# A change to a kernel

A Trainium2 kernel in Tile. Each change is traced through the code before it is run; then its result is given, and at the end why.

## The inputs

From the reference program:

~~~python
D_MODEL = 1024
BATCH = 1
SEQ = 1024
DEPTH = 2
N_MIXERS = 2
N_A_LAYERS = (DEPTH + 1) // 2
N_B_LAYERS = DEPTH // 2
RMS_EPS = 1e-6
LRU_WIDTH = D_MODEL
LRU_HEADS = 4
LRU_BLOCK = LRU_WIDTH // LRU_HEADS
CONV_WIDTH = 4
LRU_C = 8.0
RWKV_HEAD = 64
RWKV_HEADS = D_MODEL // RWKV_HEAD
DECAY_LORA = 64
AAA_LORA = 64
GATE_LORA = 128
RWKV_GN_EPS = 64e-5
MEM_LEN = 256
MEM_HEADS = 4
MEM_HEAD_DIM = D_MODEL // MEM_HEADS
D_FF = 4 * D_MODEL
kernel_name = "hybrid_rglru_rwkv7_memxattn"
~~~

The reference program's inputs, by name, type and shape:

~~~text
x: float32 [1, 1024, 1024]
mem: float32 [1, 256, 1024]
ln_gains: float32 [2, 6, 1024]
mem_norm: float32 [1024]
a_conv_w: float32 [1, 4, 1024]
a_conv_b: float32 [1, 1024]
a_w_in: float32 [1, 1024, 2048]
a_b_in: float32 [1, 2048]
a_gate_w: float32 [1, 2, 4, 256, 256]
a_gate_b: float32 [1, 2, 4, 256]
a_lambda: float32 [1, 1024]
a_w_out: float32 [1, 1024, 1024]
a_b_out: float32 [1, 1024]
b_mu: float32 [1, 6, 1024]
b_w_rkv: float32 [1, 3, 1024, 1024]
b_w0: float32 [1, 1024]
b_w1: float32 [1, 1024, 64]
b_w2: float32 [1, 64, 1024]
b_a0: float32 [1, 1024]
b_a1: float32 [1, 1024, 64]
b_a2: float32 [1, 64, 1024]
b_g1: float32 [1, 1024, 128]
b_g2: float32 [1, 128, 1024]
b_k_k: float32 [1, 1024]
b_k_a: float32 [1, 1024]
b_r_k: float32 [1, 16, 64]
b_gn_g: float32 [1, 1024]
b_gn_b: float32 [1, 1024]
b_w_o: float32 [1, 1024, 1024]
c_w_q: float32 [2, 1024, 1024]
c_w_kv: float32 [2, 1024, 2048]
c_w_o: float32 [2, 1024, 1024]
m_w_up: float32 [2, 1024, 4096]
m_w_down: float32 [2, 4096, 1024]
~~~

## The kernel

This version passes the check below. Parts that the changes do not touch are left out, as marked.

~~~python
from contextlib import ExitStack
import concourse.bass as bass
import concourse.tile as tile
from concourse import mybir
from concourse.masks import make_identity
F32 = mybir.dt.float32
F32R = mybir.dt.float32r
AF = mybir.ActivationFunctionType
ALU = mybir.AluOpType
AX = mybir.AxisListType
# ... lines 11 to 22 stand in the diff
class Nothing:
    def __getattr__(self, name):
        return self
    def __getitem__(self, key):
        return self
    def __call__(self, *a, **k):
        return self
    def __iter__(self):
        return iter([self, self])
class Net:
    def __init__(self, ctx, tc, I, plan=None):
# ... lines 34 to 40 stand in the diff
        self.n = 0
        if self.rec:
            self.tc = self.nc = self.ctx = Nothing()
            ctx = tc = Nothing()
        else:
            self.tc, self.nc, self.ctx = tc, tc.nc, ctx
        self.cpool = ctx.enter_context(tc.tile_pool(name="cp", bufs=1))
        self.up = ctx.enter_context(tc.tile_pool(name="up", bufs=1))
        self.zp = ctx.enter_context(tc.tile_pool(name="zp", bufs=1))
        self.sp = ctx.enter_context(tc.tile_pool(name="sp", bufs=24))
        self.pstack = None
        self.psum_layout(4, 0)
# ... lines 53 to 59 left out
        self.mem = [self.unit() for _ in range(2)]
        for i, t in enumerate(self.mem):
# ... lines 62 to 71 left out
    def unit(self, dt=F32, tag="u"):
        return self.up.tile([128, 1024], dt, name=self.nm(tag), tag=tag, bufs=BUFS[tag])
    def half_big(self, shape, dt=F32):
        return self.zp.tile([128] + shape, dt, name=self.nm("z"), tag="z", bufs=2)
    def big(self, shape=(8, 512)):
        return [self.half_big(list(shape)) for _ in range(2)]
    def small(self, n=4):
        return self.sp.tile([128, 4], F32, name=self.nm("s"), tag="s")[:, :n]
    def psum_layout(self, two, one):
        if self.rec:
            self.pp = self.pq = Nothing()
            return
        if self.pstack is not None:
            self.pstack.close()
        self.pstack = self.ctx.enter_context(ExitStack())
        pool = lambda n, b: self.pstack.enter_context(self.tc.tile_pool(name=self.nm(n), bufs=b, space=PSUM))
        self.pp = pool("pp", two) if two else None
        self.pq = pool("pq", one) if one else None
    def psum(self):
        return self.pp.tile([128, 1024], F32, name=self.nm("p"), tag="p")
    def bank(self):
        return self.pq.tile([128, 512], F32, name=self.nm("q"), tag="q")
    def dram(self, shape, dt=F32):
        n = self.nm("d")
        return self.dp.tile(shape, dt, name=n, tag=n)
    def cols(self):
        nc, I = self.nc, self.I
        self.col_rows = rows = []
# ... lines 100 to 102 left out
        def add(name, ap, n):
            nonlocal pos
            rows.append((ap.rearrange("a (k p) -> (a k) p", p=128), pos, n * 8))
            self.coli[name] = pos
            pos += n * 8
# ... lines 108 to 123 left out
    def cols_fill(self, queue, upto):
# ... lines 125 to 132 left out
        p = self.part()
# ... lines 134 to 144 left out
        return t
    def split(self, src, h=None, l=None, view=None, eng=None):
        h = self.unit(F32R) if h is None else h
        l = self.unit(F32R) if l is None else l
        hv, lv = (h, l) if view is None else (view(h), view(l))
        self.nc.scalar.copy(hv, src)
        (eng or self.nc.vector).tensor_tensor(lv, src, hv, ALU.subtract)
        return h, l
    def load(self, desc):
# ... lines 154 to 168 stand in the diff
                f = (2 * desc[2] + i) * 128
                dma(t.rearrange("p (k f) -> p k f", f=128), w[:, f:f + 128].rearrange("(k p) f -> p k f", p=128))
            return two
        raw = self.unit()
        if kind == "f":
            dma(raw.rearrange("p (k f) -> p k f", f=128), w.rearrange("(k p) f -> p k f", p=128))
        elif kind == "k":
            n = 128 // len(w)
            for i, r in enumerate(w):
                dma(raw[i * n:i * n + n], r)
        elif kind == "g":
            for g in range(2):
                dma(raw[:, g * 512:g * 512 + 512].rearrange("p (k j) -> p k j", k=2),
                    w[g].rearrange("(k p) j -> p k j", p=128))
        elif kind == "v":
            dma(raw.rearrange("p (k f) -> p k f", f=256), w.rearrange("(k p) f -> p k f", p=128))
        return raw
# ... lines 186 to 192 stand in the diff
        while self.within(i, self.loaded, self.depth + self.ahead):
            self.raws[self.loaded] = self.load(self.plan[self.loaded])
            self.loaded += 1
            self.advance(i)
# ... lines 197 to 203 stand in the diff
            raw = self.raws.pop(j)
            kind = self.plan[j][0]
# ... lines 206 to 220 stand in the diff
        return self.take(("k", rows if isinstance(rows, list) else [rows]))
    def mm3(self, o, a, b, first, last, **kw):
        ah, al = a
        bh, bl = b
        mm = self.nc.tensor.matmul
        mm(o, ah, bh, start=first, stop=False, **kw)
        mm(o, ah, bl, start=False, stop=False, **kw)
        mm(o, al, bh, start=False, stop=last, **kw)
    def rstd(self, src, junk, n=D, eps=EPS, ss=None):
        nc = self.nc
        if ss is None:
            ss = self.small(1)
            nc.scalar.activation(junk, src, AF.Square, accum_out=ss)
# ... lines 234 to 243 left out
    def half(self, n=512, tiles=None):
        m = 1024 // n
        c = KT // m
        tiles = [self.unit(F32R) for _ in range(2 * c)] if tiles is None else tiles
        h, l = tiles[:c], tiles[c:]
        at = lambda t, k: t[k // m][:, (k % m) * n:(k % m) * n + n]
        return [(at(h, k), at(l, k)) for k in range(KT)]
    def transpose_in(self, xs, g, raw=None, dst=None):
        nc = self.nc
        n = 128 * len(xs)
# ... lines 254 to 261 stand in the diff
            h, l = dst[k]
            nc.scalar.activation(h, o, AF.Copy, scale=gc)
            if raw is not None:
                nc.scalar.activation(raw(k), o, AF.Copy, scale=gc)
                nc.gpsimd.tensor_tensor(l, raw(k), h, ALU.subtract)
            else:
                nc.vector.scalar_tensor_tensor(l, o, gc, h, ALU.mult, ALU.subtract)
        return dst
    def combine_in(self, xs, hf, g, B):
        nc = self.nc
        raw = B.setdefault("raw", {})
# ... lines 273 to 281 stand in the diff
        def parts(name, ts, big=False):
            if big:
                z = self.half_big([4, 1024], F32R)
                st = [z[:, i, :] for i in range(4)]
            else:
                st = [self.unit(F32R) for _ in range(4)]
            for i, t in enumerate(ts):
                self.split(t, st[i], st[2 + i])
            at = lambda o, k: st[o + k // 2][:, (k % 2) * 512:(k % 2) * 512 + 512]
            B[name] = [(at(0, k), at(2, k)) for k in range(4)]
        r = lambda h, j: [raw[h, 2 * j + i] for i in range(2)]
        if hf == 0:
            parts("b11", r(0, 0), True)
            parts("b21", r(0, 1), True)
            return
        b11, b21, b12, b22 = r(0, 0), r(0, 1), r(1, 0), r(1, 1)
        for i in range(2):
            nc.vector.tensor_sub(b11[i], b12[i], b11[i])
            nc.gpsimd.tensor_tensor(b12[i], b22[i], b12[i], ALU.subtract)
        t1, t3 = b11, b12
        parts("t1", t1)
        t2 = [self.unit() for _ in range(2)]
        for i in range(2):
            nc.vector.tensor_sub(t2[i], b22[i], t1[i])
            nc.gpsimd.tensor_tensor(b21[i], b21[i], t2[i], ALU.subtract)
        parts("t2", t2)
        parts("t3", t3)
        parts("b22", b22)
        parts("t4", b21)
        del B["raw"]
    def combine_w(self, two, first):
        nc = self.nc
        f0, f1 = two
        a, b = slice(0, 512), slice(512, 1024)
        s, t = self.unit(), self.unit()
        sub = lambda o, x, y: nc.gpsimd.tensor_tensor(o, x, y, ALU.subtract)
        nc.gpsimd.tensor_tensor(s[:, a], f1[:, a], f1[:, b], ALU.add)
        sub(s[:, b], s[:, a], f0[:, a])
        sub(t[:, a], f0[:, a], f1[:, a])
        sub(t[:, b], f0[:, b], s[:, b])
        sh, sl = self.split(s)
        th, tl = self.split(t)
        u = self.unit(F32R)
        self.split(f1[:, b], u[:, a], u[:, b])
        h, l = first
# ... lines 327 to 350 stand in the diff
            ks = slice(k * 128, k * 128 + 128)
            self.mm3(o, (h[:, ks], l[:, ks]), b[k], first and k == 0, last and k == 3, skip_group_check=True)
    def cphase(self, w, n, B, func, evac, ahead=2):
        nc = self.nc
        a, b = slice(0, 512), slice(512, 1024)
        st = {}
# ... lines 357 to 363 stand in the diff
            self.product(z, (h[:, b], l[:, b]), B["b21"], True, True)
            nc.vector.tensor_add(c0[:, a], c0[:, a], z)
            st[i] = x, c0, c1, two, first
        def finish(i):
            x, c0, c1, two, first = st[i]
            st[i] = x, [], c0, c1, self.combine_w(two, first)
        def p6(x, y, c0, c1, A):
# ... lines 371 to 377 stand in the diff
            self.product(x, A["s3"], B["t3"], False, False)
            nc.vector.tensor_add(c1[:, b], c1[:, b], x)
        def p3(x, y, c0, c1, A):
            self.product(y[0], A["s4"], B["b22"], False, True)
            nc.vector.tensor_add(c0[:, b], c0[:, b], y[0])
        def p4(x, y, c0, c1, A):
            self.product(x, A["a22"], B["t4"], False, True)
            nc.scalar.activation(c1[:, a], x, func)
        def end(i):
            c0, c1 = st.pop(i)[2:4]
            nc.scalar.activation(c0, c0, func)
            nc.scalar.activation(c1[:, b], c1[:, b], func)
            behind.append(evac(i, c0, c1))
        behind = []
# ... lines 392 to 414 stand in the diff
            ws = [self.wf(w, f) for f in pair]
            ps = [self.psum() for _ in pair]
            for hf in range(2):
                for (wh, wl), p in zip(ws, ps):
                    for k in range(KT):
                        ks = slice(k * 128, k * 128 + 128)
                        s = slice(hf * 512, hf * 512 + 512)
                        self.mm3(p[:, s], (wh[:, ks], wl[:, ks]), x[hf][k],
                                 k == 0, k == KT - 1)
                        if hf and self.between:
                            self.between.pop(0)()
                self.catch_up()
            for f, p in zip(pair, ps):
                evac(f, p)
    def tile_of(self, z):
        return lambda tt: z[tt // 4][:, :, (tt % 4) * 128:(tt % 4) * 128 + 128]
    def tphase(self, rows, z, post):
        zs = {}
        def zsplit(tt):
            if tt < 8:
                zs[tt] = self.split(z(tt), view=lambda t: t.rearrange("p (k t) -> p k t", t=128))
        zsplit(0)
        ws = [self.wk(r) for r in rows]
        zsplit(1)
        for tt in range(8):
            zsplit(tt + 2)
            zh, zl = zs.pop(tt)
            p = self.psum()
            for k in range(KT):
                ks = slice(k * 128, k * 128 + 128)
                wh, wl = ws[k]
                for n in range(2):
                    s = slice(n * 512, n * 512 + 512)
                    self.mm3(p[:, s], (zh[:, ks], zl[:, ks]), (wh[:, s], wl[:, s]), k == 0, k == KT - 1)
            post(tt, p)
    def catch_up(self):
        while self.later:
            self.later.pop(0)()
    def tail(self, grow, xsrc, xdst, nextg, raw=None, last=False, combine=False):
        nc = self.nc
# ... lines 455 to 460 stand in the diff
            xt.append(self.transpose_in(xs, nextg, None if raw is None else (lambda k: raw[hf][:, k, :])))
        todo, held = {}, {}
        def fetch(tt):
            if tt < 8 and tt not in held:
                held[tt] = self.unit()
                nc.sync.dma_start(held[tt], xsrc[tt * 128:tt * 128 + 128, :])
        def first(tt, src, ss):
            o = self.unit()
            r = self.rstd(src, o, ss=ss)
            for n in range(1 + FETCH[last]):
                fetch(tt + n)
            x = held[tt]
            def second():
                if last and tt >= HALVES:
                    for n in range(2):
                        s = slice(n * 512, n * 512 + 512)
                        y = self.unit()
                        nc.vector.scalar_tensor_tensor(y[:, s], src[:, s], r, gb[:, s], ALU.mult, ALU.mult)
                        nc.vector.tensor_add(y[:, s], y[:, s], x[:, s])
                        (nc.sync, nc.scalar)[n].dma_start(xdst[tt * 128:tt * 128 + 128, s], y[:, s])
                    return
                nc.vector.scalar_tensor_tensor(o, src, r, gb, ALU.mult, ALU.mult)
                nc.vector.tensor_add(x, o, x)
                nc.sync.dma_start(xdst[tt * 128:tt * 128 + 128, :], x)
                if last:
                    return
                rn = self.rstd(x, o)
                def third():
                    nc.vector.tensor_scalar(o, x, rn, None, ALU.mult)
                    st["xs"].append(o)
                    if tt % 4 == 3:
                        self.later.append(lambda xs=st["xs"]: turn(xs, tt // 4))
                        st["xs"] = []
                todo[tt, 2] = third
            todo[tt, 1] = second
# ... lines 496 to 502 stand in the diff
    def head(self, x, g, raw=None, beside=(0, 0)):
        xt = []
        ts = [self.unit() for _ in range(8)]
        for i, t in enumerate(ts):
            self.nc.sync.dma_start(t, x[i * 128:i * 128 + 128, :])
        for hf in range(2):
            xs = [self.prenorm_tile(t) for t in ts[hf * 4:hf * 4 + 4]]
            self.memkv(0, beside[hf])
            xt.append(self.transpose_in(xs, g, None if raw is None else (lambda k: raw[hf][:, k, :])))
        return xt
    def lncol(self, layer, i):
        return self.coli["ln"] + (layer * 6 + i) * 8
# ... lines 515 to 529 left out
    def rglru(self, xt, post):
        nc, I = self.nc, self.I
# ... lines 532 to 536 left out
        def u_head(hd):
            def evac(f, p):
# ... lines 539 to 546 left out
                conv[k] = (c, *self.split(c))
            self.fphase(w_in, [8 + 2 * hd, 9 + 2 * hd], xt, evac)
        def g_head(hd):
            wh, wl = self.take(("g", I["a_gate_w"][0, :, hd]))
            for j in range(2):
                k = 2 * hd + j
                t = []
                for g in range(2):
                    p = self.psum()
                    for hf in range(2):
                        s = slice(hf * 512, hf * 512 + 512)
                        for i in range(2):
                            o = (g * 2 + i) * 256 + j * 128
                            _, ch, cl = conv[2 * hd + i]
                            self.mm3(p[:, s], (wh[:, o:o + 128], wl[:, o:o + 128]), (ch[:, s], cl[:, s]), i == 0, i == 1)
                    y = self.unit()
                    nc.scalar.activation(y, p, AF.Tanh, bias=self.gbh[:, g * 8 + k:g * 8 + k + 1], scale=0.5)
                    t.append(y)
                t1, t2 = t
# ... lines 566 to 568 left out
                nc.scalar.activation(q, t1, AF.Exp, bias=sn, scale=sn)
                nc.scalar.activation(t1, t1, AF.Tanh, bias=sc, scale=sc)
                a = self.unit()
                nc.vector.scalar_tensor_tensor(a, q, 1.0, t1, ALU.add, ALU.mult)
                nc.vector.tensor_scalar(a, a, -1.0, 1.0, ALU.mult, ALU.add)
                nc.scalar.activation(t1, t1, AF.Sqrt, scale=0.25)
                nc.vector.scalar_tensor_tensor(t1, q, 1.0, t1, ALU.add, ALU.mult)
                nc.vector.scalar_tensor_tensor(t1, t2, 1.0, t1, ALU.add, ALU.mult)
                nc.vector.tensor_mul(t1, t1, conv[k][0])
                h = self.unit()
                nc.vector.tensor_tensor_scan(h, a, t1, 0.0, ALU.mult, ALU.add)
                hs[k] = h
        ys = {}
        def y_tiles(fs):
# ... lines 583 to 586 left out
            self.fphase(w_in, fs, xt, evac)
# ... lines 588 to 601 left out
        def post_b(tt, p):
            t = self.unit()
            nc.vector.tensor_add(t, p, bb)
            post(tt, t)
        w = I["a_w_out"][0]
        self.tphase([w[k * 128:k * 128 + 128, :] for k in range(KT)], self.tile_of(z), post_b)
    def memory(self):
        nc, I = self.nc, self.I
        ts = self.mem
        self.mtd = self.dram([4, 128, 1024])
        self.kvd = [self.dram([8, 128, 512]) for _ in range(2)]
        self.kv_done = [0, 0]
        self.kv_store = None
        tiles = [self.unit(F32R) for _ in range(4)]
        self.mt = self.half(256, tiles)
        self.transpose_in([self.prenorm_tile(t) for t in ts], self.coli["mem_norm"], dst=self.mt)
        self.mt_tiles = tiles
    def memory_out(self):
        for i, t in enumerate(self.mt_tiles):
            self.pin(self.nc.sync.dma_start(self.mtd[i], t.bitcast(F32)))
    def memory_again(self):
        tiles = [self.unit(F32R) for _ in range(4)]
        for i, t in enumerate(tiles):
            self.nc.gpsimd.dma_start(t, self.mtd[i])
        self.mt = self.half(256, tiles)
    def memkv(self, layer, n):
        nc, w = self.nc, self.I["c_w_kv"][layer]
        for i in range(self.kv_done[layer], self.kv_done[layer] + n):
            p = self.part()
            for j in range(2):
                if i < 4:
                    f = 2 * i + j
                    wh, wl = self.wf(w, f)
                    for k in range(KT):
                        ks = slice(k * 128, k * 128 + 128)
                        self.mm3(p[:, j * 256:j * 256 + 256], (wh[:, ks], wl[:, ks]), self.mt[k], k == 0, k == KT - 1)
                else:
                    c = 1024 + (i - 4) * 256
                    wh, wl = self.take(("v", w[j * 512:j * 512 + 512, c:c + 256]))
                    for k in range(4):
                        ks = slice(k * 256, k * 256 + 256)
                        h, l = self.mt[j * 4 + k]
                        for m in range(2):
                            ms = slice(m * 128, m * 128 + 128)
                            self.mm3(p[:, m * 256:m * 256 + 256], (h[:, ms], l[:, ms]), (wh[:, ks], wl[:, ks]),
                                     j + k + m == 0, j == 1 and k == 3 and m == 1)
            t = self.unit()
            nc.scalar.copy(t[:, 0:512], p)
            self.kv_flush()
            self.kv_store = self.kvd[layer][i], t
        self.kv_done[layer] += n
    def kv_flush(self):
        if self.kv_store is not None:
# ... lines 655 to 657 left out
    def kv_load(self, layer):
        nc = self.nc
        kt, vt = [], []
        for q in range(2):
            t = self.unit()
            for e in range(2):
                nc.sync.dma_start(t[:, e * 512:e * 512 + 512], self.kvd[layer][2 * q + e])
            kt.append(t)
        for m in range(2):
            t = self.unit()
            nc.sync.dma_start(t.rearrange("p (b c) -> p b c", c=256),
                              self.kvd[layer][4:8, :, m * 256:m * 256 + 256].rearrange("b p c -> p b c"))
            vt.append(t)
        return kt, vt
    def xattn(self, layer, xt, post):
        nc, I = self.nc, self.I
        q = {}
        def evac(f, p):
            q[f] = self.split(p)
        if layer == 0:
            self.memkv(1, 8)
        self.kv_flush()
        kt, vt = self.kv_load(layer)
        self.fphase(I["c_w_q"][layer], list(range(8)), xt, evac)
        kt, vt = [[self.split(t) for t in x] for x in (kt, vt)]
        z = self.big()
        def scores(hd, hf):
            p = self.psum()
            for i in range(4):
                tt = hf * 4 + i
                ts = slice(tt * 128, tt * 128 + 128)
                for j in range(2):
# ... lines 690 to 693 left out
                    self.mm3(p[:, i * 256:i * 256 + 256], (qh[:, ts], ql[:, ts]), (kh[:, ks], kl[:, ks]), j == 0, j == 1)
# ... lines 695 to 699 left out
            for i in range(4):
                s = slice(i * 256, i * 256 + 256)
                nc.scalar.activation(e[:, s], p[:, s], AF.Exp, bias=mx[:, i:i + 1], scale=1.0 / 16.0, accum_out=sm[:, i:i + 1])
# ... lines 703 to 707 left out
        def flip(e):
            p = self.psum()
# ... lines 710 to 713 left out
            return self.split(p)
        def values(hd, hf, pt):
            ph, pl = pt
            p = self.psum()
            for j in range(2):
                c = slice(hd * 256 + j * 128, hd * 256 + j * 128 + 128)
                for mt in range(2):
                    s = slice(mt * 512, mt * 512 + 512)
                    vh, vl = vt[mt]
                    self.mm3(p[:, j * 512:j * 512 + 512], (vh[:, c], vl[:, c]), (ph[:, s], pl[:, s]), mt == 0, mt == 1)
            nc.scalar.copy(z[hf][:, 2 * hd:2 * hd + 2, :], p.rearrange("p (j t) -> p j t", t=512))
        steps = [(hd, hf) for hd in range(4) for hf in range(2)]
        es, pts = {}, {}
        for i in range(len(steps) + 2):
            if i < len(steps):
                es[i] = scores(*steps[i])
            if 1 <= i <= len(steps):
                pts[i - 1] = flip(es.pop(i - 1))
            if i >= 2:
                values(*steps[i - 2], pts.pop(i - 2))
        w = I["c_w_o"][layer]
        self.tphase([w[k * 128:k * 128 + 128, :] for k in range(KT)], self.tile_of(z), post)
# ... lines 736 to 816 stand in the diff
POST = lambda nc: nc.vector
LC = 0.5 * 0.6065306597126334
def rwkv_consts(self):
    nc = self.nc
    c = self.const
    self.omu = c([128, 48], "omu")
    nc.vector.tensor_scalar(self.omu, self.colv("mu", 48), -1.0, 1.0, ALU.mult, ALU.add)
    self.w0h = c([128, 8], "w0h")
    nc.vector.tensor_scalar(self.w0h, self.colv("w0"), 0.5, None, ALU.mult)
# ... lines 826 to 853 left out
def rwkv_make_mix(self, X, i, hf):
    nc = self.nc
    out = []
    for j in range(KT // 2):
# ... lines 858 to 865 left out
        h, l = self.split(m)
        out += [(h[:, s], l[:, s]) for s in (slice(0, 512), slice(512, 1024))]
    return out
def rwkv_lora_weights(self, parts):
    nc = self.nc
    raw = self.unit()
# ... lines 872 to 874 left out
    for w, mu, n in parts:
# ... lines 876 to 882 left out
    return [self.split(t) for t in (prev, now)]
def rwkv_early(self):
    rwkv_consts(self)
    I = self.I
    return rwkv_lora_weights(self, [(I["b_w1"][0], 1, 64), (I["b_a1"][0], 4, 64)])
def rwkv(self, X, xt, lw_wa, post):
    nc, I = self.nc, self.I
    mm = nc.tensor.matmul
    hgd = self.dram([128, 1024])
    Vd = self.dram([1024, 2, 512])
    XTd = self.dram([128, 8, 1024])
    G1d, G2d = (self.dram([128, 8, 1024]) for _ in range(2))
    Pd = self.dram([1024, 1024])
    MVd, STd = (self.dram([128, 8, 2, 1024]) for _ in range(2))
    Mod = self.dram([8, 2, 32, 16, 32])
    Ld = self.dram([4, 2, 2, 2, 16, 32, 32])
    Xd = self.dram([4, 2, 2, 2, 16, 32, 32])
    Xnd = self.dram([8, 2, 16, 32, 32])
    self.psum_layout(2, 4)
    lw_g = rwkv_lora_weights(self, [(I["b_g1"][0], 5, 128)])
    maps = [(lw_wa, self.unit(), self.unit()), (lw_g, self.unit(), self.unit())]
    raw = self.unit()
    nc.sync.dma_start(raw[0:64, :], I["b_w2"][0])
    nc.sync.dma_start(raw[64:128, :], I["b_a2"][0])
    wa2 = self.split(raw)
    xk = []
    for hf in range(2):
        o = hf * 512
        for lw, sh, hid in maps:
            ps = [self.bank() for _ in range(2)]
            for (wh, wl), p in zip(lw, ps):
                for k in range(KT):
                    ks = slice(k * 128, k * 128 + 128)
                    self.mm3(p, (wh[:, ks], wl[:, ks]), xt[hf][k], k == 0, k == KT - 1)
            nc.scalar.copy(sh[:, o:o + 512], ps[0])
            nc.vector.tensor_add(hid[:, o + 1:o + 512], ps[1][:, 1:], sh[:, o:o + 511])
            if hf:
                nc.vector.tensor_add(hid[:, 512:513], ps[1][:, 0:1], sh[:, 511:512])
            else:
                nc.vector.tensor_copy(hid[:, 0:1], ps[1][:, 0:1])
        if hf:
            h = maps[0][2]
            nc.scalar.activation(h[0:64, :], h[0:64, :], AF.Tanh)
            hwa = self.split(h)
        self.catch_up()
        xk.append(rwkv_make_mix(self, X, 2, hf))
# ... lines 929 to 938 left out
    def decay(f):
        cs = slice(f * 128, f * 128 + 128)
        c1 = lambda t: t[:, f:f + 1]
        lw, a = self.unit(), self.unit()
        for t, r, b in ((lw, slice(0, 64), self.w0h), (a, slice(64, 128), self.a0h)):
            for hf in range(2):
                s = slice(hf * 512, hf * 512 + 512)
                p = self.bank()
                self.mm3(p, (wa2[0][r, cs], wa2[1][r, cs]), (hwa[0][r, s], hwa[1][r, s]), True, True)
                nc.scalar.activation(t[:, s], p, AF.Tanh, bias=c1(b), scale=0.5)
# ... lines 949 to 958 left out
    def prep(f, pk):
        cs = slice(f * 128, f * 128 + 128)
        c1 = lambda t: t[:, f:f + 1]
# ... lines 962 to 965 left out
        nc.vector.tensor_scalar(kp, a, self.col("k_a", f), c1(self.kam), ALU.mult, ALU.add)
        nc.vector.tensor_mul(kp, kp, pk)
        sq = self.unit()
        nc.scalar.activation(sq, kk, AF.Square)
        nc.vector.tensor_mul(a, a, kk)
        at = kk
        nc.vector.scalar_tensor_tensor(ch(at)[:, :, 1:], ch(kk)[:, :, 1:], -1.0, ch(P)[:, :, :63], ALU.mult, ALU.mult)
        nc.vector.tensor_scalar(at[:, ::64], kk[:, ::64], -1.0, None, ALU.mult)
        nc.sync.dma_start(MVd[:, f, 0, :], at)
# ... lines 975 to 979 left out
        st_k[f] = sq, a, at
    def sums(f):
        ps = sm[f] = self.bank()
        for tt in range(8):
            self.between.append(lambda tt=tt: mm(ps[:, tt * 2:tt * 2 + 2], st_k[f][0][:, tt * 128:tt * 128 + 128], self.ind,
                                                 start=True, stop=True))
    def gram(f):
        sq, a, at = st_k.pop(f)
        ps = sm.pop(f)
        d2 = self.sp.tile([128, 16], F32, name=self.nm("d2"), tag="d2", bufs=3)
        nc.vector.tensor_scalar(d2.rearrange("p (h t) -> p h t", h=2), ps[:, 0:16].rearrange("p (t h) -> p h t", h=2), 1e-24, None, ALU.max)
# ... lines 991 to 997 left out
        for e in range(2):
            pg = self.bank()
            for c in range(8):
                s = slice(c * 64, c * 64 + 64)
                sc = slice(e * 512 + c * 64, e * 512 + c * 64 + 64)
                for h in range(2):
                    rs = slice(h * 64, h * 64 + 64)
                    mm(pg[rs, s], a[rs, sc], at[rs, sc], start=True, stop=True)
# ... lines 1006 to 1013 left out
    def solve(q):
        L, xt_, tmp = (self.unit() for _ in range(3))
# ... lines 1016 to 1045 left out
    def merge(q):
        for f in (2 * q, 2 * q + 1):
# ... lines 1048 to 1051 left out
            ps = self.bank()
            for c in range(16):
                s = slice(c * 32, c * 32 + 32)
                for h in range(2):
                    mm(ps[r1[h], s], XN[r0[h], 512 + c * 32:544 + c * 32], XN[r0[h], s], start=True, stop=True, tile_position=(h * 64, h * 64 + 32))
            for h in range(2):
                nc.scalar.copy(XN[r1[h], 512:1024], ps[r1[h], :])
            ps = self.bank()
            for c in range(16):
                s = slice(c * 32, c * 32 + 32)
                for h in range(2):
                    mm(ps[r0[h], s], XN[r1[h], 512 + c * 32:544 + c * 32], xc[r1[h], c, 32:64],
                       start=True, stop=True, tile_position=(h * 64 + 32, h * 64))
            for h in range(2):
                nc.scalar.copy(xc[r0[h], :, 32:64], ps[r0[h], :].rearrange("p (c t) -> p c t", t=32))
            nc.sync.dma_start(XTd[:, f, :], XT)
    def aside(step):
        for fn, steps in ((solve_store, ST), (merge, ME), (merge_load, ML), (solve, SO)):
            if step in steps:
                fn(steps.index(step))
    self.depth, self.ahead = DA
    xr, xv = [], []
    for f in range(8):
        decay(f)
        if f == 7:
            self.later.append(lambda: xr.append(rwkv_make_mix(self, X, 0, 0)))
# ... lines 1078 to 1083 left out
    xr.append(rwkv_make_mix(self, X, 0, 1))
# ... lines 1085 to 1092 left out
    for fs in turns:
        for f in fs:
            early(f)
        if len(fs) > 1:
            self.later.append(lambda: xv.append(rwkv_make_mix(self, X, 3, 0)))
# ... lines 1098 to 1103 left out
    xv.append(rwkv_make_mix(self, X, 3, 1))
    lowr = self.half_big([4, 1024], F32R)
    raw = self.unit()
    nc.sync.dma_start(raw, hgd)
    hg = self.split(raw, lowr[:, 0, :], lowr[:, 1, :])
    raw = self.unit()
    nc.sync.dma_start(raw, I["b_g2"][0])
    g2 = self.split(raw, lowr[:, 2, :], lowr[:, 3, :])
    vk = []
    def evac_v(f, p):
        cs = slice(f * 128, f * 128 + 128)
        vt = self.unit()
        nc.scalar.copy(vt, p)
        pr, kp = ld.pop(f)
        nc.vector.scalar_tensor_tensor(pr, pr, self.col("r_k", f), kp, ALU.mult, ALU.mult)
        if f % 2 == 0:
            vk[:] = [self.unit() for _ in range(2)]
        for e in range(2):
            pt = self.bank()
            for i in range(4):
                tt = e * 4 + i
                nc.tensor.transpose(pt[:, i * 128:i * 128 + 128], vt[:, tt * 128:tt * 128 + 128], self.ident)
            nc.scalar.copy(vk[e].rearrange("p (t h g i) -> p t h g i", h=2, g=2, i=64)[:, :, :, f % 2, :],
# ... lines 1127 to 1132 left out
        for e in range(2):
            s = slice(e * 512, e * 512 + 512)
            bp = self.bank()
            mm(bp, self.ones, pr[:, s], start=True, stop=True)
            nc.vector.tensor_mul(vt[:, s], vt[:, s], bp)
            gp = self.bank()
            self.mm3(gp, (g2[0][:, cs], g2[1][:, cs]), (hg[0][:, s], hg[1][:, s]), True, True)
            nc.scalar.activation(g1[:, s], gp, AF.Copy, scale=self.col("gn_g", f))
            nc.vector.scalar_tensor_tensor(vt[:, s], vt[:, s], self.col("gn_b", f), gp, ALU.add, ALU.mult)
        for src, dst in ((g1, G1d), (vt, G2d)):
            for h in range(2):
                nc.sync.dma_start(dst[(f % 2) * 64:(f % 2) * 64 + 64, (f // 2) * 2 + h, :], src[h * 64:h * 64 + 64, :])
    def early(f):
        cs = slice(f * 128, f * 128 + 128)
        ld[f] = [self.unit() for _ in range(2)]
# ... lines 1148 to 1153 left out
    def load(n):
# ... lines 1155 to 1157 left out
        if n < 2:
# ... lines 1159 to 1161 left out
            mvb.append(mv)
        mv = mvb[n % 2]
        sts = []
        for g in range(2):
            st = self.unit().rearrange("p (e q w t) -> p e q w t", e=2, q=4, w=2)
            for e in range(2):
                es = slice(n * 128 + e * 64, n * 128 + e * 64 + 64)
                nc.sync.dma_start(st[:, e], STd[:, 4 * g:4 * g + 4, :, es])
            sts.append(st)
# ... lines 1171 to 1176 left out
        for e in range(2):
            c, cs = 2 * n + e, slice(e * 64, e * 64 + 64)
            cst[c] = dict(st=[t[:, e] for t in sts], mv=mv[:, :, :, :, cs], xt=xu[:, :, cs],
                          pcs=pcs[:, e], pcc=self.pc[:, c * 8:c * 8 + 8].unsqueeze(2), gts=[])
    def load_late(n):
# ... lines 1182 to 1185 left out
        for e in range(2):
# ... lines 1187 to 1189 left out
            svs.append(svv(sv))
        gs = [self.unit().rearrange("p (k t) -> p k t", t=128) for _ in range(2)]
        for t, d in zip(gs, (G1d, G2d)):
# ... lines 1193 to 1195 left out
    def scan_scale(c):
# ... lines 1197 to 1201 left out
        for g in range(2):
            qs = slice(4 * g, 4 * g + 4)
            nc.gpsimd.tensor_tensor(scv[:, qs], s["st"][g], s["pcc"][:, qs].unsqueeze(3).broadcast_to([128, 4, 2, 64]), ALU.mult)
# ... lines 1205 to 1275 left out
    self.depth, self.ahead = 2, 3
# ... lines 1277 to 1279 left out
    for c in range(16):
# ... lines 1281 to 1287 left out
        W, U, S, wsb = [], [], [], []
# ... lines 1289 to 1342 left out
    rows = []
# ... lines 1344 to 1347 left out
def network(net, I, out):
# ... lines 1349 to 1354 left out
    xt = net.head(x[0], net.lncol(0, 0), beside=START[1:])
# ... lines 1356 to 1358 left out
    post, nxt = net.tail(g(0, 1), x[0], x[1], net.lncol(0, 2))
    net.rglru(xt, post)
    for l in range(2):
        if l == 1:
            xt = nxt
            post, nxt = net.tail(g(1, 1), x[3], x[4], net.lncol(1, 2))
            rwkv(net, raw, xt, early[0], post)
        post, xt = net.tail(g(l, 3), x[3 * l + 1], x[3 * l + 2], net.lncol(l, 4), combine=True)
        net.xattn(l, nxt, post)
        raw = []
        if l == 0:
            post, nxt = net.tail(g(0, 5), x[2], x[3], net.lncol(1, 0), raw=raw)
        else:
            post, nxt = net.tail(g(1, 5), x[5], x[6], None, last=True)
        net.mlp(l, xt, raw, post, (lambda: early.append(rwkv_early(net))) if l == 0 else None)
def kernel(**inputs):
# ... lines 1375 to 1378 left out
    arrays, I = {}, {}
    for name in inputs:
        a = np.ascontiguousarray(inputs[name])
        arrays["in_" + name] = a
        I[name] = nc.dram_tensor("in_" + name, a.shape, mybir.dt.from_np(a.dtype), kind="ExternalInput").ap()
# ... lines 1384 to 1391 left out
~~~

## The check

Each version is built for the chip and then run in the instruction-level simulator with its race detector on. The run must end, and the outputs must be finite and agree with the reference within bounds. A version can fail by a data race, a semaphore race, a deadlock, NaN or inf, wrong values, a read of memory that it has not written, or a refusal by the build. The simulator fills memory that was never written with NaN and refuses most reads of bytes that still belong to an earlier tile. Tile gives a tile its slot at its first write; tiles of one tag take their slots in the order in which the code first writes them, while other ready work may be reordered; a deadlock over slots is found when the kernel is built. The race detector takes semaphore waits and drains, with what follows from them, as order. Queue order serves between TensorE's matmuls and transposes, except in the row-tile case below; on another engine it does not order a compute instruction's write after an earlier compute instruction's read, whatever the distance. It also counts as data races, when nothing orders them, two engines on one PSUM bank and 32-partition quadrant, reads included; two matmuls from different row tiles of one tiling mode into one bank and quadrant; and two Pool instructions in which different Q7 cores both read or both write the same 16 partitions, the cores being counted from each operand's start partition. A wait on an engine's compute instruction covers its earlier compute instructions. Most reads of SBUF or PSUM bytes last written under another tensor's name are refused, padding included.

## Change 1, to the kernel above

~~~diff
--- before.py
+++ after.py
@@ -11,12 +11,15 @@
 PSUM = bass.MemoryType.PSUM
 DRAM = bass.MemoryType.DRAM
 BUFS = {"u": 45}
-LATE = 4
+LATE = 2
 FETCH = (0, 2)
 HALVES = 6
 START = (1, 2, 2)
 UP = (2, 2)
 DOWN = (2, 2)
+DSUMS = {"t1": ((0, 0), (0, 1), (0, 0)), "t2": ((0, 0), (1, 1), (0, 0)),
+         "t3": ((0, 1), (1, 1), (0, 1)), "t4": ((1, 0), (1, 0), (0, 0))}
+ROOM = {"w": 2}
 D = 1024
 KT = 8
 EPS = 1e-6
@@ -34,7 +37,7 @@
         self.rec = plan is None
         self.plan = [] if self.rec else plan
         self.taken = self.loaded = self.split_done = 0
-        self.raws, self.parts = {}, {}
+        self.raws, self.parts, self.rows = {}, {}, {}
         self.later, self.between = [], []
         self.depth, self.ahead = 2, 3
         self.I = I
@@ -154,15 +157,20 @@
         kind, w = desc[0], desc[1]
         dma = self.nc.sync.dma_start
         if kind == "d":
+            v = w.rearrange("(j e p) (n c) -> e n p j c", e=2, p=128, n=2)
+            raw = {}
+            for e, n in ((0, 0), (1, 0), (0, 1), (1, 1)):
+                raw[e, n] = [self.unit() for _ in range(2)]
+                for i, t in enumerate(raw[e, n]):
+                    dma(t.rearrange("p (j c) -> p j c", j=2), v[e, n, :, 2 * i:2 * i + 2, :])
+            return raw
+        if kind == "a":
             two = [self.unit() for _ in range(2)]
             for i, t in enumerate(two):
-                dma(t, w[i * 128:i * 128 + 128, :])
+                dma(t.rearrange("p (j c) -> p j c", j=2), self.spill[w][:, desc[2], 2 * i:2 * i + 2, :])
             return two
-        if kind == "a":
-            two = [self.unit()[:, 0:896] for _ in range(2)]
-            for j, t in enumerate(two):
-                dma(t.rearrange("p (q t) -> p q t", t=128), self.spill[w][:, j, :, desc[2]])
-            return two
+        if kind == "b":
+            return None
         if kind == "w":
             two = [self.unit() for _ in range(2)]
             for i, t in enumerate(two):
@@ -186,7 +194,7 @@
     def take(self, desc):
         if self.rec:
             self.plan.append(desc)
-            return Nothing() if desc[0] in "da" else (Nothing(), Nothing())
+            return Nothing() if desc[0] in "dab" else (Nothing(), Nothing())
         i = self.taken
         assert self.plan[i][0] == desc[0], (self.plan[i], desc)
         self.taken += 1
@@ -197,7 +205,7 @@
         self.advance(i)
         return self.parts.pop(i)
     def within(self, i, j, room):
-        return j < len(self.plan) and sum(1 + (e[0] in "wd") for e in self.plan[i + 1:j + 1]) <= room
+        return j < len(self.plan) and sum(ROOM.get(e[0], 1) for e in self.plan[i + 1:j + 1]) <= room
     def advance(self, i):
         while self.split_done < self.loaded and self.within(i, self.split_done, self.depth):
             j = self.split_done
@@ -206,15 +214,21 @@
             if kind == "w":
                 self.parts[j] = raw, self.split(raw[0])
             elif kind == "d":
-                self.parts[j] = self.combine_d(raw)
+                self.parts[j] = self.rows[self.plan[j][2]] = raw
             elif kind == "a":
-                hl = [[self.unit(F32R)[:, 0:896] for _ in range(2)] for _ in raw]
-                self.parts[j] = [self.split(t, *x) for t, x in zip(raw, hl)]
+                self.parts[j] = [self.split(t) for t in raw]
+            elif kind == "b":
+                self.parts[j] = self.combine_d(*self.plan[j][1:])
             else:
                 self.parts[j] = self.split(raw)
             self.split_done += 1
     def part(self):
         return self.bank() if self.pq is not None else self.psum()[:, 0:512]
+    def halves(self):
+        if self.pq is not None:
+            return [self.bank() for _ in range(2)]
+        p = self.psum()
+        return [p[:, 0:512], p[:, 512:1024]]
     def wf(self, w, f):
         return self.take(("f", w[:, f * 128:f * 128 + 128]))
     def wk(self, rows):
@@ -254,8 +268,8 @@
         dst = self.half(n) if dst is None else dst
         for k in range(KT):
             if k % 2 == 0:
-                p = self.psum()
-            o = p[:, (k % 2) * 512:(k % 2) * 512 + n]
+                p = self.halves()
+            o = p[k % 2][:, :n]
             for i, x in enumerate(xs):
                 nc.tensor.transpose(o[:, i * 128:i * 128 + 128], x[:, k * 128:k * 128 + 128], self.ident)
             gc = self.colt[:, g + k:g + k + 1]
@@ -273,9 +287,9 @@
         for k in range(KT):
             if k % 2 == 0:
                 t = raw[hf, k // 2] = self.unit()
-                pair = self.psum()
+                pair = self.halves()
             o = slice((k % 2) * 512, (k % 2) * 512 + 512)
-            p = pair[:, o]
+            p = pair[k % 2]
             for i, x in enumerate(xs):
                 nc.tensor.transpose(p[:, i * 128:i * 128 + 128], x[:, k * 128:k * 128 + 128], self.ident)
             nc.scalar.activation(t[:, o], p, AF.Copy, scale=self.colt[:, g + k:g + k + 1])
@@ -327,24 +341,14 @@
         return {"a11": (h[:, a], l[:, a]), "a12": (h[:, b], l[:, b]), "a22": (u[:, a], u[:, b]),
                 "s1": (sh[:, a], sl[:, a]), "s2": (sh[:, b], sl[:, b]),
                 "s3": (th[:, a], tl[:, a]), "s4": (th[:, b], tl[:, b])}
-    def combine_d(self, two):
-        nc = self.nc
-        f0, f1 = two
-        a, b = slice(0, 512), slice(512, 1024)
-        s, t = self.unit(), self.unit()
-        sub = lambda o, x, y: nc.gpsimd.tensor_tensor(o, x, y, ALU.subtract)
-        sub(s[:, a], f0[:, b], f0[:, a])
-        sub(s[:, b], f1[:, b], s[:, a])
-        sub(t[:, a], f1[:, b], f0[:, b])
-        sub(t[:, b], f1[:, a], s[:, b])
-        u = self.unit(F32R)
-        self.split(f0[:, a], u[:, a], u[:, b])
-        wh, wl = self.split(f1)
-        sh, sl = self.split(s, eng=nc.gpsimd)
-        th, tl = self.split(t, eng=nc.gpsimd)
-        return {"b11": (u[:, a], u[:, b]), "b21": (wh[:, a], wl[:, a]), "b22": (wh[:, b], wl[:, b]),
-                "t1": (sh[:, a], sl[:, a]), "t2": (sh[:, b], sl[:, b]),
-                "t3": (th[:, a], tl[:, a]), "t4": (th[:, b], tl[:, b])}
+    def combine_d(self, name, g):
+        f = self.rows[g]
+        if name in DSUMS:
+            o, x, y = DSUMS[name]
+            for i in range(2):
+                self.nc.gpsimd.tensor_tensor(f[o][i], f[x][i], f[y][i], ALU.subtract)
+            return [self.split(f[o][0]), self.split(f[o][1], eng=self.nc.gpsimd)]
+        return [self.split(t) for t in f[{"b11": (0, 0), "b21": (1, 0), "b22": (1, 1)}[name]]]
     def product(self, o, a, b, first, last):
         h, l = a
         for k in range(4):
@@ -357,7 +361,7 @@
         def begin(i):
             two, first = self.take(("w", w, i))
             h, l = first
-            x, z = [self.psum()[:, a] for _ in range(2)]
+            x, z = self.part(), self.part()
             c0, c1 = self.unit(), self.unit()
             self.product(x, (h[:, a], l[:, a]), B["b11"], True, False)
             nc.scalar.copy(c0[:, a], x)
@@ -371,7 +375,7 @@
             self.product(x, A["s2"], B["t2"], False, False)
             nc.scalar.copy(c0[:, b], x)
         def p5(x, y, c0, c1, A):
-            y.append(self.psum()[:, a])
+            y.append(self.part())
             self.product(y[0], A["s1"], B["t1"], True, False)
             nc.scalar.copy(c1[:, b], y[0])
         def p7(x, y, c0, c1, A):
@@ -392,23 +396,28 @@
         def rest():
             while behind:
                 behind.pop(0)()
-        for i in range(ahead):
-            begin(i)
-            finish(i)
-        self.catch_up()
-        for step in (p5, p6, p7, p3, p4):
-            for i in range(ahead):
-                step(*st[i])
-        for i in range(ahead):
-            end(i)
-        for i in range(ahead, n):
+        def together(two, mid=lambda: None):
+            for i in two:
+                if i == n - 1:
+                    self.depth, self.ahead = 0, 0
+                begin(i)
+                finish(i)
+            mid()
+            for step in (p5, p6, p7, p3, p4):
+                for i in two:
+                    step(*st[i])
+            for i in two:
+                end(i)
+        together(range(ahead), self.catch_up)
+        for i in range(ahead, n - 2):
             begin(i)
             finish(i)
             rest()
             for step in (p6, p5, p7, p3, p4):
                 step(*st[i])
             end(i)
-        rest()
+        together(range(n - 2, n), rest)
+        return rest
     def fphase(self, w, fs, x, evac):
         for i in range(0, len(fs), 2):
             pair = fs[i:i + 2]
@@ -455,6 +464,7 @@
         gb = self.bcast(grow)
         st = {"xs": []}
         xt = {} if combine else []
+        mlp = last or raw is not None
         def turn(xs, hf):
             if combine:
                 return self.combine_in(xs, hf, nextg, xt)
@@ -496,7 +506,7 @@
         def post(tt, src, ss=None):
             self.catch_up()
             first(tt, src, ss)
-            for t, n in ((tt - 1, 1), (tt - 2, 2)) + (((7, 1), (6, 2), (7, 2)) if tt == 7 else ()):
+            for t, n in ((tt - 1, 1), (tt - 2, 2)) + (((tt, 1), (tt - 1, 2), (tt, 2)) if tt == 7 or mlp and tt == 3 else ()):
                 if (t, n) in todo:
                     todo.pop((t, n))()
         return post, xt
@@ -736,81 +746,81 @@
     def mlp(self, layer, xt, raw, post, late=None):
         nc, I = self.nc, self.I
         up, down = I["m_w_up"][layer], I["m_w_down"][layer]
-        self.spill = spill = [self.dram([128, 2, 7, 4, 128]) for _ in range(8)]
+        self.spill = spill = [self.dram([128, 7, 4, 512]) for _ in range(4)]
+        half = lambda t: t.rearrange("p (e c) -> p e c", e=2)
         def out(i, c0, c1):
+            to = spill[i // 4][:, :, i % 4, :]
             for c in (c0, c1):
                 nc.scalar.activation(c, c, AF.Square)
+            nc.sync.dma_start(to[:, 0], c0[:, 0:512])
+            nc.sync.dma_start(to[:, 1:3], half(c1))
             def sums():
-                r11, r21 = [c0.rearrange("p (q e t) -> p e q t", e=2, t=128)[:, e] for e in range(2)]
-                r12, r22 = [c1.rearrange("p (q e t) -> p e q t", e=2, t=128)[:, e] for e in range(2)]
-                st = [self.unit().rearrange("p (e q t) -> p e q t", e=2, t=128) for _ in range(2)]
-                s1, s2, s3, s4 = [t[:, e] for t in st for e in range(2)]
+                r11, r21 = [half(c0)[:, e] for e in range(2)]
+                r12, r22 = [half(c1)[:, e] for e in range(2)]
+                st = [self.unit() for _ in range(2)]
+                s1, s2, s3, s4 = [half(t)[:, e] for t in st for e in range(2)]
                 tt = nc.gpsimd.tensor_tensor
                 tt(s1, r21, r22, ALU.add)
                 tt(s2, s1, r11, ALU.subtract)
+                nc.gpsimd.dma_start(to[:, 3:5], half(st[0]))
                 tt(s3, r11, r21, ALU.subtract)
                 tt(s4, r12, s2, ALU.subtract)
-                g, j = i // 2, i % 2
-                both = lambda c: c.rearrange("p (q e t) -> p e q t", e=2, t=128)
-                put = lambda q, src: nc.sync.dma_start(spill[g][:, j, q], src)
-                put(0, r11)
-                for q, t in ((1, both(c1)), (3, st[0]), (5, st[1])):
-                    for e in range(2):
-                        put(q + e, t[:, e])
+                nc.gpsimd.dma_start(to[:, 5:7], half(st[1]))
             return sums
         self.depth, self.ahead = UP
-        self.cphase(up, 16, xt, AF.Relu, out)
+        self.psum_layout(0, 8)
+        rest = self.cphase(up, 16, xt, AF.Relu, out)
         self.depth, self.ahead = DOWN
         acc = self.big((4, 1024))
         raw += [t.rearrange("p t (k c) -> p (t k) c", c=512) for t in acc]
-        A = dict(p1=0, p2=1, p4=2, p5=3, p6=4, p7=5, p3=6)
-        B = dict(p1="b11", p2="b21", p4="t4", p5="t1", p6="t2", p7="t3", p3="b22")
-        W = lambda g, j: self.take(("d", down[(4 * g + 2 * j) * 128:(4 * g + 2 * j + 2) * 128, :]))
         left, right = slice(0, 512), slice(512, 1024)
-        nxt = [W(0, 0), W(0, 1)]
-        for g in range(8):
-            ws, nxt = nxt, []
+        steps = (("p1", 0, "b11", "x", True, False, ((0, left, True),)),
+                 ("p2", 1, "b21", "z", True, True, ((0, left, False),)),
+                 ("p5", 3, "t1", "y", True, False, ((1, right, True),)),
+                 ("p6", 4, "t2", "x", False, False, ((0, right, True),)),
+                 ("p3", 6, "b22", "y", False, True, ((0, right, False),)),
+                 ("p7", 5, "t3", "x", False, False, ((1, right, False),)),
+                 ("p4", 2, "t4", "x", False, True, ((1, left, True),)))
+        W = lambda g: self.take(("d", down[g * 1024:g * 1024 + 1024, :], g))
+        W(0)
+        for g in range(4):
             if late is not None and g == LATE:
                 late()
-            for p in range(4):
-                at = [acc[p // 2][:, (2 * p + e) % 4, :] for e in range(2)]
-                r = self.take(("a", g, p))
-                x, y, z = [self.psum()[:, left] for _ in range(3)]
-                def prod(o, n, first, last):
-                    q = slice(A[n] * 128, A[n] * 128 + 128)
-                    for j in range(2):
-                        self.mm3(o, [t[:, q] for t in r[j]], ws[j][B[n]], first and j == 0, last and j == 1, skip_group_check=True)
-                def add(o, src, new=False):
-                    if new and g == 0:
-                        nc.scalar.copy(o, src)
-                    else:
-                        nc.vector.tensor_add(o, o, src)
-                prod(x, "p1", True, False)
-                add(at[0][:, left], x, True)
-                prod(z, "p2", True, True)
-                add(at[0][:, left], z)
-                prod(y, "p5", True, False)
-                add(at[1][:, right], y, True)
-                prod(x, "p6", False, False)
-                add(at[0][:, right], x, True)
-                prod(y, "p3", False, True)
-                add(at[0][:, right], y)
-                prod(x, "p7", False, False)
-                add(at[1][:, right], x)
-                prod(x, "p4", False, True)
-                add(at[1][:, left], x, True)
-                if g < 7 and p in (1, 2):
-                    nxt.append(W(g + 1, p - 1))
-                if g == 7:
-                    post(2 * p, at[0])
-                    if layer == 1 and p == 3:
+            ps = {}
+            for n, (name, qa, qb, bank, begins, ends, to) in enumerate(steps):
+                if n == 5 and g < 3:
+                    W(g + 1)
+                A = self.take(("a", g, qa))
+                B = self.take(("b", qb, g))
+                for p in range(4):
+                    if begins:
+                        ps[bank, p] = self.bank()
+                    o = ps[bank, p]
+                    for j in range(4):
+                        at = slice((j % 2) * 512 + p * 128, (j % 2) * 512 + p * 128 + 128)
+                        bt = slice((j % 2) * 512, (j % 2) * 512 + 512)
+                        self.mm3(o, [t[:, at] for t in A[j // 2]], [t[:, bt] for t in B[j // 2]],
+                                 begins and j == 0, ends and j == 3, skip_group_check=True)
+                    for e, s, new in to:
+                        to_ = acc[e][:, p, s]
+                        if new and g == 0:
+                            nc.scalar.copy(to_, o)
+                        else:
+                            nc.vector.tensor_add(to_, to_, o)
+                    if g == 3 and name == "p3":
+                        post(p, acc[0][:, p, :])
+                    if g == 3 and name == "p7" and layer == 1 and p == 3:
                         sq = [self.small(1) for _ in range(2)]
-                        for s, o in zip((right, left), sq):
-                            nc.scalar.activation(self.unit()[:, s], at[1][:, s], AF.Square, accum_out=o)
-                        nc.gpsimd.tensor_tensor(sq[0], sq[0], sq[1], ALU.add)
-                        post(7, at[1], sq[0])
-                    else:
-                        post(2 * p + 1, at[1])
+                        nc.scalar.activation(self.unit()[:, right], acc[1][:, 3, right], AF.Square, accum_out=sq[0])
+                    if g == 3 and name == "p4":
+                        if layer == 1 and p == 3:
+                            nc.scalar.activation(self.unit()[:, left], acc[1][:, 3, left], AF.Square, accum_out=sq[1])
+                            nc.gpsimd.tensor_tensor(sq[0], sq[0], sq[1], ALU.add)
+                            post(7, acc[1][:, 3, :], sq[0])
+                        else:
+                            post(4 + p, acc[1][:, p, :])
+                if g == 0 and n == 1:
+                    rest()
 SO, ST, ML, ME = (2, 5, 7, 10), (6, 7, 8, 11), (10, 9, 11, 14), (12, 10, 13, 16)
 DA = (2, 1)
 LD = 6
~~~

### Trace

1. Hunks in order.
- Constants: `LATE` 4 to 2; new `DSUMS`, `ROOM = {"w": 2}`; new dict `rows`.
- `load`: "d" fills 8 "u" units; "a" fills 2 units from `spill[w][:, qa]`; "b" loads nothing.
- `take`, `within`, `advance`: "d" is stored raw in `rows[g]`; "b" calls `combine_d(name, g)`.
- `halves()` gives two banks or one `psum()`; used by `transpose_in`, `combine_in`.
- `combine_d`: in-place GpSimd subtracts, then splits.
- `cphase`: `part()` for x, z, y; the last pair is interleaved; `rest` is returned uncalled.
- `tail`: `post` also flushes at tt == 3 when `mlp`.
- `mlp`: `spill` is 4 x [128,7,4,512]; `psum_layout(0, 8)`; new step-major down loop.

2. PSUM layout after layer 0. `mlp` calls `self.psum_layout(0, 8)`, so `pp = None`. Is `self.psum()` reached before a new layout? `post` reaches `transpose_in`, which now uses `halves()` and so banks. What `rwkv_early` calls is partly left out. `rwkv` sets `psum_layout(2, 4)` right after its DRAM tiles. Later `scores` and `tphase` need `pp`, present under (4, 0); lines 1205 to 1275 are left out. After layer 1's `mlp` nothing follows. No printed `psum()` call meets `None`.

3. Deferred turns at `mlp` entry. `post(7)` of the xattn tail appends `turn(xs, 1)` to `later`; it runs at `mid = self.catch_up` inside `cphase`, now after the layout switch. `combine_in` takes `halves()`, so banks. Live "q" tiles then: x0, x1, z0, z1 (z released after its add) and rotating pairs; under 8. At the end of `mlp`, `post(7)` leaves a turn in `later`, run at `self.catch_up()` in `rwkv` under (2, 4): `halves()` takes 2 of 4 banks while the `ps` pair is already evacuated. `xt[1]` is read at hf = 1, after that call. Closed.

4. PSUM slots in the down loop, 8 banks. p1 opens x0..x3, p2 opens z0..z3: 8 live. p5 opens y0..y3; z tiles are released by their single add in p2, so y takes those. x lives until p4, y until p3. At g = 3, step p3: `post(p, acc[0][:, p, :])`; `post(3)` with `mlp` flushes, and the `third` of tile 3 appends the turn. It runs at the `catch_up` of `post(4)` in step p4, when all y are released by p3 adds: 4 free banks. For g+1, x0 at p1 needs a bank; y banks are free. No cycle.

5. Accumulation flags. Each group has its own bank. x: start at p1 j = 0, then p6, p7, p4 without start, read in between by an add; the Trainium skill, PSUM page, states a synchronised mid-group read is allowed. y: p5 then p3. Each start clears only its own bank. Sound.

6. Token layout. `out` now reads `half(c0)` as e outermost, where the old code used "(q e t)". Old: r11 = even token tiles of c0, r21 = odd tiles, of c0's 1024 columns. c0[:, a] and c0[:, b] are token halves 0 and 1 (B holds `raw[0]` as b11/b21 and `raw[1]` as b12/b22). So c0, c1 are two feature tiles over all 1024 tokens. New: r11 = c0 tokens 0..511, r21 = c0 tokens 512..1023; r12, r22 likewise of c1. Spill indices: 0 r11, 1 r12, 2 r22, 3 s1, 4 s2, 5 s3, 6 s4, matching `steps`: p1 0, p2 1, p5 3, p6 4, p3 6, p7 5, p4 2. Outputs: `acc[0][:, p]` is token tile p, `acc[1][:, p]` tile 4+p; `post(p)` and `post(4 + p)` agree. `tile_of`-style `raw` views keep shape (8, 512).

7. Feature pairing. `load` "w" uses `f = (2 * desc[2] + i) * 128` for two raw tiles, but these are combined: a11, a12 are the K halves of f0, a22 of f1. So c0 is feature tile 2i and c1 is feature tile 2i+1 of `up`. `spill[g][:, :, j]` holds i = 4g + j, features (8g + 2j + e). Down view: "(j e p) (n c)" on rows g*1024.., row = j*256 + e*128 + p, tile 8g + 2j + e. Matches. `raw[e, n][i]` holds j = 2i, 2i+1 at columns 0, 512; `A[j // 2]` and `B[j // 2]` with `(j % 2) * 512` agree.

8. Weight sums, in plan order b11, b21, t1, t2, b22, t3, t4. With f[e, n] = b(e+1)(n+1): t1: f00 = f01 − f00 = b12 − b11. t2: f00 = f11 − f00 = b22 − t1. t3: f01 = f11 − f01 = b22 − b12. t4: f10 = f10 − f00 = b21 − t2. These equal the old formulas. b11 is split before t1 overwrites f00, b21 before t4, and t1 reads f01 before t3; `advance` traces in plan order, and Tile orders the overwrite after the split reads. `rows[g+1]` is set at the "d" entry, which precedes that group's "b" entries, and `rows[g]` remains for t3, t4.

9. Spill read before write? `rest()` for i = 14, 15 runs at g = 0, n = 1; it writes `spill[3][:, 3:7, 2:4]`, first loaded at g = 3. For `spill[0]`, all writes are traced long before. Prefetch: `within` room 4 counts each entry as 1, a "w" as 2, so lookahead reaches only a few entries; `depth, ahead = 0, 0` is set before `begin(15)`. At `take` of w14 with UP: room 4 covers w15 (2), then d0 (1), a(0,0) (1): 8 + 2 units loaded early, from `spill[0]`, written already. With room 0 at `take` of w15, `loaded` is ahead and w15 was split at depth 2. Fine. `rest` as `mid` flushes i = 13. With `together(range(2))`, both sums wait until i = 2's `rest()`.

10. The "u" tag, 45 slots, at i = 14, 15. B holds t1, t2, t3, b22, t4: 20 units (b11, b21 in "z"). Code order: `take` w14 loads d0 (8) and a (2): 30 held until the down loop. w14: raw 2 + split 2; w15: raw 2 + split 2: 38. Pending c0, c1 of i = 13 wait for `rest`, traced after finish(15): 40. begin(14): c0, c1: 42. finish(14): s, t: 44; split(s) sh: 45, sl: 46th. What can release first? Correction on lookahead: at `take` w14, `within` is tested with j = `loaded`; at w13 room 4 covers w14, w15; at w14 it covers w15, d0, a. The count stands.

11. Releases at that point. Tile may run i = 13's sums only when their `st` units are written, and these come later in tag order, so c0, c1 of 13 stay. f0 of w14 is released after the subtracts into s and t (its split was earlier): 44 − 1 = 43, with f1 kept for u. sh, sl: 45. s released: 44; th 45; tl needs a slot while t is held. Held: 20 B, 10 prefetch, 4 of w15, 2 of i = 13, c0, c1, f1, h, l, t, sh, sl, th = 20+10+4+2+2+1+2+1+2+1 = 45. f1 waits for u, later in order; h, l wait for p6-free products none after p2? `a11`, `a12` are returned but only begin reads h, l; so both release after the z product: 43. tl 44, t freed 43, u 44, f1 freed 43; i = 14 holds c0, c1, sh, sl, th, tl, u = 7.

12. Continue. Held: 20 + 10 + 2 + 7 + 4 (w15) = 43. begin(15): c0, c1: 45. h, l of w15 release after products: 43. s, t: 45; f0 freed: 44; sh 45; sl needs a 46th. Candidates: s needs sl written; t needs th; f1 needs u; i = 14's parts need p5..p4 — these allocate no unit, only banks, so they may be reordered ahead: p5(14) needs B and A only. Running p5, p6, p7, p3, p4 for i = 14 frees sh, sl, th, tl, u. Bank order: y14 follows x15, z15 in tag "q", all writable. Five slots return; finish(15) completes, then the sums of 13.

13. Down loop peak. B is released after the steps. At n = 5, lookahead holds d(g) up to 6 raw, d(g+1) 8, split A and B 8 to 16, raws 4: about 34, plus c tiles of 14, 15 early, the `late` weights (4 to 7) at g = 2, and tail units (about 8 to 12) at g = 3 with no next d. Under 45, narrowly.

14. Engines. New GpSimd DMAs are F32 to F32 from SBUF; GpSimd touches no PSUM; all Pool operands in these hunks start at partition 0.

15. Weighing. Indices, flags and sums close. The riskiest place is the "u" slot count at i = 15, which reaches 45 and is closed only because steps p5..p4 of i = 14 allocate no unit; constants held in "u" by left-out lines could turn it into a build deadlock. Forecast: a pass.

Verdict before the run: it passes the check (chance of passing: 62 in 100).

### Result

The version passed the check.

## Why change 1 passed

A near version deadlocked:

~~~text
DeadlockException: Deadlock detected!
Tile u1122_7352 (needed by I-7354, InstTensorCopy from kernel.py::153) is waiting for a slot of tag 'u' of pool 'up' (bufs=45); all of that tag's slots are held by u1073_7130, u1074_7131, u1077_7138, u1078_7139, u1079_7142, u1080_7143, u1081_7146, u1082_7147, u1083_7150, u1084_7151, u1087_7156, u1088_7157, u1105_7291, u1111_7329, u1112_7330, u1113_7333, u1114_7336, u1115_7337, u1116_7340, u1117_7341, u1118_7344, u1119_7345, u1120_7348, u1121_7349, u801_5271, u849_5447, u850_5448, u851_5449, u852_5450, u855_5461, u856_5462, u857_5463, u858_5464, u859_5469, u860_5470, u861_5471, u862_5472, u863_ [cut]
[cut]
~~~

From that version to this one:

~~~diff
--- before.py
+++ after.py
@@ -20,5 +20,5 @@
 DSUMS = {"t1": ((0, 0), (0, 1), (0, 0)), "t2": ((0, 0), (1, 1), (0, 0)),
          "t3": ((0, 1), (1, 1), (0, 1)), "t4": ((1, 0), (1, 0), (0, 0))}
-ROOM = {"w": 2, "d": 0}
+ROOM = {"w": 2}
 D = 1024
 KT = 8
@@ -399,4 +399,6 @@
         def together(two, mid=lambda: None):
             for i in two:
+                if i == n - 1:
+                    self.depth, self.ahead = 0, 0
                 begin(i)
                 finish(i)
~~~

The deciding place is tag "u" (45 slots) in `together(range(n - 2, n), rest)`. A tile gets its slot at its first write, in code order within a tag (the check's stated rule).

`c1` is first written in `p5`, after finish(15) and the sums of 13. Of the tiles held after finish(14), only `h`, `l` of w15 and `sh`, `sl` of i = 14 can free before finish(15) writes its own tiles.

After finish(14), 43 are held: 20 B, 8 "d", 2 "a", 2 of i = 13, 6 of i = 14, 4 of w15, and one more (u801_5271, likely `gb`).

`self.depth, self.ahead = 0, 0` makes the `take` of w15 load and split nothing. With those four slots freed, finish(15) fits in 44, the sums of 13 fit in 45, and then `c1` gets its slot.

The near version kept (2, 2) with `"d": 0`. That `take` loaded a second "a" (45); four freed (41); the first "a" was split (+4, −2: 43); the first b11 pair followed (45). The message shows u1122_7352 waiting at a copy, likely the second b11 split in `split`. Those splits free only in the down loop, whose banks follow cphase's, so the cycle closes.

`split` is unchanged in the passing kernel; there the zero room protects it. Either hunk alone: not run.

On a chip. No chip run of this version is shown, and a pass in the simulator leaves that open.

The trace in hindsight. The right place, by a partly wrong cause. Steps 10 to 12 decided it.

- Step 10, "30 held until the down loop": the 20 of B free in the last steps of `cphase`.
- Step 10, "begin(14): c0, c1: 42": `c1` takes no slot there; 41.
- Step 11, "= 7": i = 14 holds 6.
- Step 12, "begin(15): c0, c1: 45": the same slip; 44. From there `sl` would fit in 45, and the first tile short of a slot would be `tl`.
- Step 12, "these allocate no unit", repeated in step 15: `p5` first writes `c1`.
- Step 12, "Five slots return": two, `sh` and `sl`; `th`, `tl`, `u` wait for `c1`.

Step 9 quoted the zero-room line without crediting it for slots. One further "u" tile went uncounted; step 15 flagged it as resting on left-out lines, as step 2 did its own. Step 13 was an estimate. The result settles all three for the check.

To carry over. When a change interleaves loop trips or alters prefetch depth under one tag with fixed `bufs`, count slots from each tile's first write in code order. Include what every lookahead load and split holds until a later phase.
